# A change to a kernel

A Trainium2 kernel in raw Bass. Each change is traced through the code before it is run; then its result is given, and at the end why.

## The inputs

From the reference program:

~~~python
D_MODEL = 2048
BATCH = 1
SEQ = 256
DEPTH = 2
N_MIXERS = 2
N_RET_LAYERS = (DEPTH + 1) // 2
N_POOL_LAYERS = DEPTH // 2
EPS = 1e-6
N_RET_HEADS = 8
RET_QK_DIM = D_MODEL
RET_V_DIM = 2 * D_MODEL
RET_HEAD_QK = RET_QK_DIM // N_RET_HEADS
RET_HEAD_V = RET_V_DIM // N_RET_HEADS
RET_GATE_DIM = RET_V_DIM
RET_IN_COLS = 2 * RET_QK_DIM + RET_V_DIM + RET_GATE_DIM
RET_CHUNK = 128
ROPE_BASE = 10000.0
POOL_WIDTH = 2 * D_MODEL
POOL_WINDOWS = (2, 4, 8, 16)
POOL_GROUPS = len(POOL_WINDOWS)
POOL_GROUP_DIM = POOL_WIDTH // POOL_GROUPS
DEPTH_2 = 1
CHUNK = 64
PLE_DIM = 256
DN_HEADS = 16
DN_HEAD_DIM = 128
DN_WIDTH = DN_HEADS * DN_HEAD_DIM
SHORT_CONV = 4
CONV_CH = D_MODEL
CONV_KERNEL = 31
N_BRANCHES = 2
IN_SIZES = (3 * DN_WIDTH,
            DN_WIDTH,
            DN_HEADS,
            DN_HEADS,
            2 * CONV_CH,
            CONV_CH,
            N_BRANCHES * D_MODEL)
IN_COLS = sum(IN_SIZES)
_drawn_inputs = setup_inputs
def setup_inputs(seed=0):
    out = dict(first_inputs(seed))
    for name, value in second_inputs(seed + 1).items():
        if name != "x":
            out[name + "_2"] = value
    return out
def setup_inputs(seed=0):
    import zlib
    import numpy as np
    out = dict(_drawn_inputs(seed))
    spreads = {}
    factors = {'pool_b_grp': 8.0, 'b_gate_2': 8.0, 'b_dw_2': 3.751, 'ln_g_2': 2.978, 'ln_b_2': 8.0}
    for name, (base, spread) in spreads.items():
        noise = np.random.default_rng([zlib.crc32(name.encode()), seed]).standard_normal(out[name].shape)
        drawn = base * np.exp(spread * noise) if base else spread * noise
        out[name] = __import__('jax').numpy.asarray(drawn.astype(out[name].dtype))
    for name, factor in factors.items():
        out[name] = (out[name] * factor).astype(out[name].dtype)
    return out
~~~

## The kernel

This version passes the check below. Parts that the changes do not touch are left out, as marked.

~~~python
from contextlib import ExitStack
import concourse.bass as bass
import numpy as np
from concourse import mybir
F32 = mybir.dt.float32
F32R = mybir.dt.float32r
ALU = mybir.AluOpType
ACT = mybir.ActivationFunctionType
AX = mybir.AxisListType
P = 128
SEQ = 256
NT = SEQ // P
DM = 2048
EPS = 1e-6
NB = 512
QT = NB // P
KPC = 2
RING = 4
K16 = DM // (KPC * P)
K32 = 2 * K16
RET_HEADS = 8
RET_QK = DM // RET_HEADS
HALF = RET_QK // 2
RET_V = 2 * DM
POOL_WINDOWS = (2, 4, 8, 16)
GROUPS = len(POOL_WINDOWS)
GDIM = 2 * DM // GROUPS
DN_HEADS = 16
HG = 4
TAPS = 4
# ... lines 31 to 37 stand in the diff
R_PER, R_N = 3 * K16, RET_HEADS
RO_PER, RO_N = 2 * K32, 2
P_PER, P_N = 4 * K16 + 2 * (GDIM // (KPC * P)), GROUPS
D_PER, D_N = 4 * K16, 4
G_PER, G_N = 5 * K16, 4
Y_PER, Y_N = 2 * K16, 4
O_PER, O_N = 2 * K16, 2
E_PER = 4
R_AT = 0
RO_AT = R_AT + R_PER * R_N
P_AT = RO_AT + RO_PER * RO_N
PO_AT = P_AT + P_PER * P_N
D_AT = PO_AT + RO_PER * RO_N
G_AT = D_AT + D_PER * D_N
Y_AT = G_AT + G_PER * G_N
O_AT = Y_AT + Y_PER * Y_N
E_AT = O_AT + O_PER * O_N
PG_AT = E_AT + E_PER
CHUNKS = PG_AT + O_PER * O_N
LN_AT = 14
C_RN = 0
C_GN = C_RN + 16
C_PN = C_GN + 32
# ... lines 61 to 70 left out
def build(nc, dram):
    with ExitStack() as outer:
# ... lines 73 to 270 left out
        def _(sp):
# ... lines 272 to 281 left out
            with sp.Fori(1, (D_AT + 2 * RING) // RING) as i:
# ... lines 283 to 289 left out
            def delta_dma(i, first):
                q = i * (D_PER // RING) + (D_AT // RING + 2)
                for j in range(D_PER):
# ... lines 293 to 314 left out
                    if j == LV - 4:
# ... lines 316 to 319 left out
                    if j == LV - 3:
# ... lines 321 to 326 left out
            with sp.Fori(1, D_N) as i:
                delta_dma(i, False)
            with sp.Fori(G_AT // RING + 2, CHUNKS // RING) as i:
# ... lines 330 to 337 left out
        def _(pool):
# ... lines 339 to 350 left out
            with pool.Fori(0, R_N) as i:
# ... lines 352 to 362 left out
            with pool.Fori(1, P_N) as i:
# ... lines 364 to 410 left out
            for i in range(D_N):
# ... lines 412 to 422 left out
            pool.wait_ge(tri_ps, D_N * TRI)
# ... lines 424 to 426 left out
            out_scale(D_N - 1)
            with pool.Fori(1, 2 * G_N) as i:
# ... lines 429 to 437 left out
        def _(act):
# ... lines 439 to 475 left out
            def head(i, first):
                q = i * (R_PER // RING) + R_AT // RING
                for j in range(R_PER):
                    split_hi(q, j + RING)
                    if first and j in (1, 3):
                        norm1((j + 3) // 2)
                    if first and j == 4:
                        for b in range(4):
                            squares(M_N1, b, quarter(H, b), XS[:, :, b * NB:(b + 1) * NB])
                    if not first and j == 1:
                        head_tail(i - 1)
                    if j == 11:
                        act.wait_ge(qkT_ps, i + 1)
                        nc.scalar.copy(qkT[:].rearrange("p a h n -> p (a h n)"),
                                       PS[:, 6:8].rearrange("p b n -> p (b n)")).then_inc(qkT_sb, 1)
                    if j == 15:
                        done(act, q, j)
                        act.wait_ge(row_rstd, M_N1 + 1)
                        by_token(vH, 2, ACT.Copy, M_N1, v_sb)
                    if j == 16:
                        act.wait_ge(sT_sb, i * 3 + 1)
                        nc.scalar.copy(sTH[:], sT).then_inc(v_sb, 1)
# ... lines 498 to 504 stand in the diff
                for j in range(K32):
                    split_hi(q, j + RING)
                    if b == 0 and j == 1:
                        head_tail(R_N - 1)
                    if b and j == 2:
                        t_split_hi(T_N2 + b - 1, aH, 4 * (b - 1), lambda c: C_PN + 4 * (b - 1) + c)
                act.wait_ge(h_out, 2 + b + 1)
                squares(M_N2, b, quarter(H, b), junk[:, 0])
            def group(i, first):
                q = i * (P_PER // RING) + P_AT // RING
                for j in range(P_PER):
                    split_hi(q, j + RING)
                    if j == 1:
                        if first:
                            t_split_hi(T_N2 + 3, aH, 12, lambda c: C_PN + 12 + c)
                        else:
                            group_tail(i - 1, 1)
                    if j in (7, 15):
                        done(act, q, j)
                        b = j // 8
                        act.wait_ge(row_rstd, M_N2 + 1)
                        by_token(pUH[:, :, b * NB:(b + 1) * NB], 2 * b, ACT.Copy, M_N2, pu_sb)
                    if j == 16:
                        act.wait_ge(pm_in, i * 16 + 16)
                        nc.scalar.copy(pMH[:], pM[:]).then_inc(pu_sb, 1)
                    if j == 19:
                        for b in range(4):
                            act.wait_ge(mix_ps, i * 4 + (b + 1))
                            nc.scalar.copy(mH[:, 2 * b:2 * b + 2].rearrange("p a n -> p (a n)"),
                                           PS[:, 4 + b]).then_inc(mix_hi, 1)
                    if j in (23, 31):
                        done(act, q, j)
                        b = j // 8 - 2
                        by_token(pZ[:, :, b * NB:(b + 1) * NB], 2 * b, ACT.Silu, M_N2, pz_sb)
                    if j == 38:
                        group_tail(i, 0)
# ... lines 541 to 547 stand in the diff
                for j in range(K32 - 1):
                    split_hi(q, j + RING)
                    if b == 0 and j == 1:
                        group_tail(P_N - 1, 1)
                if b < 3:
                    split_hi(q, K32 - 1 + RING)
                act.wait_ge(h_out, 2 + 4 + b + 1)
                squares(M_FN, b, quarter(H, b), junk[:, 0])
                act.wait_ge(fn_t2, b + 1)
                squares(M_N3, b, quarter(H if b < 3 else XS, b), junk[:, 1])
            split_hi(q, K32 - 1 + RING)
            def norm3(u):
                t_split_hi(T_N3 + u, aH, 4 * u, lambda c: C_PRE + 4 * u + c, 6 - 2 * (u % 2))
            norm3(0)
            norm3(1)
            def decays():
                act.wait_ge(ad_sb, 1)
                nc.scalar.activation(beta[:], PS[:, 5, 0:64].rearrange("p (t n) -> p t n", t=NT)[:, :, 0:DN_HEADS],
                                     ACT.Sigmoid).then_inc(beta_sb, 1)
                nc.scalar.activation(sp1[:], ad[:], ACT.Abs).then_inc(sp_a, 1)
                act.wait_ge(sp_a, 1)
                nc.scalar.activation(sp1[:], sp1[:], ACT.Exp, scale=-1.0).then_inc(sp_a, 1)
                act.wait_ge(sp_a, 2)
# ... lines 571 to 575 left out
            def delta_late(i, n):
                if n == LV:
                    act.wait_ge(tri_ps, i * TRI + M1)
                    act.wait_ge(sqn_sb, i * 2 + 2)
                    nc.scalar.copy(even_blocks(flat(gm)), even_blocks(PS[:, 4:6])).then_inc(m1_sb, 1)
                if n == LV + 2:
                    act.wait_ge(tri_ps, i * TRI + M2)
                    nc.scalar.copy(low(gm), PS[:, 4:6].rearrange("p t (h n) -> p (t h) n", n=P)[:, :, 0:P // 2]
                                   ).then_inc(m1_sb, 1)
                    act.wait_ge(tri_ps, i * TRI + UP)
                    nc.scalar.copy(iU[:].rearrange("p t h n -> p (t h n)"), PS[:, 6:8].rearrange("p b n -> p (b n)")).then_inc(iu_sb, 1)
                if n == LV + 4:
                    act.wait_ge(rec_ps, i * REC + VN0)
                    nc.scalar.copy(vn[:, 0].rearrange("p h n -> p (h n)"), PS[:, 7]).then_inc(rec_sb, 1)
                if n == LV + 5:
                    act.wait_ge(rec_ps, i * REC + ST)
                    nc.scalar.copy(st.rearrange("p h n -> p (h n)"), PS[:, 4]).then_inc(rec_sb, 1)
                if n == LV + 6:
                    act.wait_ge(rec_ps, i * REC + R1)
                    for h in range(HG):
                        nc.scalar.activation(o[:, 1, h], heads(6)[:, 0, h], ACT.Copy,
                                             scale=scalar_of(ecum, i, 1, h)).then_inc(o1_sb, 1)
                    nc.scalar.copy(oD[:, 0], PS[:, 7]).then_inc(o1_sb, 1)
                if n == LV + 7:
                    act.wait_ge(rec_ps, i * REC + VN1)
                    nc.scalar.copy(vn[:, 1].rearrange("p h n -> p (h n)"), PS[:, 4]).then_inc(rec_sb, 1)
                if n == LV + 9:
                    act.wait_ge(o1s_sb, i + 1)
                    nc.scalar.activation(qk[:].rearrange("p t h n -> p t (h n)"), oD[:], ACT.Square).then_inc(osq_sb, 1)
                if n == LV + 14:
                    t_split_hi(i + T_D, oaH, i * QT, lambda c: C_DN)
# ... lines 607 to 610 left out
            def delta(i, first):
                q = i * (D_PER // RING) + D_AT // RING
                for j in range(D_PER):
# ... lines 614 to 625 left out
                    delta_late(i, j)
                    if not first:
                        delta_late(i - 1, j + D_PER)
# ... lines 629 to 635 left out
                    if first and j == 10:
                        act.wait_ge(ba_ps, 3)
                        nc.scalar.copy(cum[:].rearrange("p t h -> p (t h)"), PS[:, 4, 0:NT * DN_HEADS]).then_inc(cum_sb, 1)
                        nc.scalar.copy(cumT[:], PS[0:2 * DN_HEADS, 4, P:2 * P]).then_inc(cum_sb, 1)
                        act.wait_ge(cum_sb, 3)
                        nc.scalar.activation(ecum[:], cum[:], ACT.Exp).then_inc(cum_sb, 1)
                    if j == (11 if first else 8):
                        act.wait_ge(dt_sub, i + 1)
                        nc.scalar.activation(dT[:], dT[:], ACT.Exp).then_inc(dt_sb, 1)
                    if j in (10, 20, 27):
                        y = (j - 9) // 9
                        act.wait_ge(conv_tap, i * 36 + 12 * (y + 1))
                        nc.scalar.activation(kqv[:, y], yD[:], ACT.Silu).then_inc(kqv_sb, 1)
                    if j in (15, 23):
                        done(act, q, j)
                        conv_first(i, j // 8)
                    if j == 12:
                        act.wait_ge(k_ps, i + 1)
                        nc.scalar.activation(gm[:].rearrange("p t h n -> p t (h n)"), PS[:, 6:8], ACT.Square).then_inc(sq_sb, 1)
                    if j == 21:
                        act.wait_ge(q_ps, i + 1)
                        nc.scalar.activation(gm[:].rearrange("p t h n -> p t (h n)"), PS[:, 4:6], ACT.Square).then_inc(sq_sb, 1)
# ... lines 658 to 664 stand in the diff
                for j in range(G_PER):
                    split_hi(q, j + RING)
                    if first:
                        delta_late(D_N - 1, j + D_PER)
                    if j == 15:
                        done(act, q, j)
                        nc.scalar.activation(sg[:], PS[:, 2:4], ACT.Sigmoid).then_inc(sgb_sb, 1)
                    if j == 23:
                        done(act, q, j)
                        nc.scalar.activation(zbT[:, bass.ds(i * QT, QT)].rearrange("p c n -> p (c n)"),
                                             PS[:, 4:6].rearrange("p b n -> p (b n)"), ACT.Silu).then_inc(zb_sb, 1)
                    if j == 31:
# ... lines 677 to 683 stand in the diff
                to = (sg, sg1)[b % 2]
                nc.scalar.activation(to[:], to[:], ACT.Sigmoid).then_inc(gb_sb, 1)
            def branch_tail(b):
                t_split_hi(b + T_Y, oaH, b * QT, None, 2 * b)
            for j in range(8 * K16):
                split_hi(Y_AT // RING, j + RING)
                if j == LN_AT:
                    for u in range(4):
                        act.wait_ge(uc_sb, u + 1)
                        if u > 1:
                            act.wait_ge(usq_ps, u - 1)
                        nc.scalar.activation(ln_tmp[u % 2], uT[:, 4 * u:4 * u + 4].rearrange("p c n -> p (c n)"),
                                             ACT.Square).then_inc(usq_sb, 1)
                if j == LN_AT + 4:
                    act.wait_ge(mean_sb, 2)
                    nc.scalar.activation(rln[:], rln[:], ACT.Sqrt).then_inc(std_sb, 1)
                if LN_AT + 6 <= j < LN_AT + 14 and j % 2 == 0:
                    u = (j - LN_AT) // 2 - 3
                    act.wait_ge(un_sb, u + 1)
                    for c in range(QT):
                        k = 4 * u + c
                        nc.scalar.activation(uT[:, k], uT[:, k], ACT.Silu, scale=cols[:, C_LNG + k:C_LNG + k + 1],
# ... lines 706 to 750 left out
        def _(dve):
# ... lines 752 to 793 left out
            def head(i, first):
# ... lines 795 to 820 left out
                            ins = nc.vector.scalar_tensor_tensor(out=vL[:, t], in0=PS[:, 2 + t],
                                                                 scalar=rstd[:, M_N1, t:t + 1],
                                                                 in1=vH[:, t].bitcast(F32), op0=ALU.mult,
                                                                 op1=ALU.subtract)
                        ins.then_inc(sT_sb, 1)
                    if j == 16:
                        dve.wait_ge(v_sb, i * 2 + 2)
                        nc.vector.tensor_tensor(sTL[:], sT, sTH[:].bitcast(F32), ALU.subtract).then_inc(sT_sb, 1)
                    if j == 19:
                        dve.wait_ge(o_ps, i + 1)
                        for t in range(NT):
                            nc.vector.bn_stats(bst[:, t], PS[:, 6 + t]).then_inc(bst_done, 1)
                        dve.wait_ge(bst_done, i * (2 * NT) + NT)
                        nc.vector.memset(carrier[:], 0.0)
                        for t in range(NT):
                            nc.vector.bn_aggr(mv[:, t], bst[:, t]).then_inc(bst_done, 1)
                    if j == 20:
                        dve.wait_ge(rrs_done, i * 2 + 2)
                        dve.wait_ge(bst_done, i * (2 * NT) + 2 * NT)
                        for t in range(NT):
                            nc.vector.tensor_scalar(oR[:, t], PS[:, 6 + t], mv[:, t, 0:1], rrs[:, t:t + 1],
                                                    ALU.subtract, ALU.mult).then_inc(on_sb, 1)
                dve.wait_ge(z_sb, i + 1)
# ... lines 844 to 850 stand in the diff
                for j in range(K32):
                    split_lo(q, j + RING)
                    if b == 0 and j == 1:
                        head_tail(R_N - 1)
                    if b and j == 2:
                        t_split_lo(T_N2 + b - 1, aH, aL, 4 * (b - 1), lambda c: C_PN + 4 * (b - 1) + c)
                done(dve, q, K32 - 1)
                nc.vector.tensor_tensor(quarter(H, b), PS[:, 2 * (b % 2):2 * (b % 2) + 2], quarter(H, b),
                                        ALU.add).then_inc(h_out, 1)
            row_total(M_N2)
            def group_tail(i, w):
                t_split_lo(i * 2 + (T_P + w), oH, oL, i * 8 + 4 * w, lambda c: i * 8 + (C_PS + 4 * w + c))
            def group(i, first):
                q = i * (P_PER // RING) + P_AT // RING
                for j in range(P_PER):
                    split_lo(q, j + RING)
                    if j == 1:
                        if first:
                            t_split_lo(T_N2 + 3, aH, aL, 12, lambda c: C_PN + 12 + c)
                        else:
                            group_tail(i - 1, 1)
                    if j in (7, 15):
                        b = j // 8
# ... lines 874 to 880 left out
                    if j == 19:
                        for b in range(4):
                            dve.wait_ge(mix_hi, i * 4 + (b + 1))
                            nc.vector.tensor_tensor(mL[:, 2 * b:2 * b + 2].rearrange("p a n -> p (a n)"), PS[:, 4 + b],
                                                    mH[:, 2 * b:2 * b + 2].rearrange("p a n -> p (a n)").bitcast(F32),
                                                    ALU.subtract).then_inc(mix_lo, 1)
                    if j in (35, 39):
                        w = (j - 35) // 4
                        done(dve, q, j)
                        if w == 0:
                            dve.wait_ge(pb_in, i * 16 + 16)
                        dve.wait_ge(t_ps, i * 4 + (T_P + w) * 2)
                        for t in range(NT):
                            ins = nc.vector.scalar_tensor_tensor(out=mz[:, t], in0=PS[:, 2 * w + t],
                                                                 scalar=cols[:, bass.ds(i * NT + (C_WIN + t), 1)],
                                                                 in1=pB[:, w * NB:(w + 1) * NB], op0=ALU.mult,
                                                                 op1=ALU.add)
                        ins.then_inc(mz_add, 1)
                        dve.wait_ge(pz_sb, i * 2 + (w + 1))
                        dve.wait_ge(mz_add, i * 2 + (w + 1))
                        nc.vector.tensor_tensor(mz[:], mz[:], pZ[:, :, w * NB:(w + 1) * NB], ALU.mult).then_inc(mz_sb, 1)
                    if j == 38:
# ... lines 903 to 909 stand in the diff
                for j in range(K32 - 1):
                    split_lo(q, j + RING)
                    if b == 0 and j == 1:
                        group_tail(P_N - 1, 1)
                if b < 3:
                    split_lo(q, K32 - 1 + RING)
                done(dve, q, K32 - 1)
                nc.vector.tensor_tensor(quarter(H, b), PS[:, 2 * (b % 2):2 * (b % 2) + 2], quarter(H, b),
                                        ALU.add).then_inc(h_out, 1)
                dve.wait_ge(row_in, 16)
                if b < 3:
                    dve.wait_ge(row_sq[M_FN], NT * (b + 1))
                else:
                    dve.wait_ge(h_out, 2 + 4 + 4)
                nc.vector.tensor_tensor(quarter(H if b < 3 else XS, b), quarter(H, b),
                                        row[:, b * NB:(b + 1) * NB][:, None, :].to_broadcast([P, NT, NB]),
                                        ALU.mult).then_inc(fn_t2, 1)
            row_total(M_FN)
            row_total(M_N3)
            dve.wait_ge(fn_t2, 4)
            nc.vector.tensor_copy(quarter(H, 3), quarter(XS, 3)).then_inc(fn_t2, 1)
            split_lo(q, K32 - 1 + RING)
# ... lines 932 to 964 left out
            def delta_late(i, n):
                if n == LV - 1:
                    dve.wait_ge(u_in, i * 64 + 64)
                    nc.vector.transpose(iT[:].rearrange("p t h n -> p (t h n)"),
                                        iU[:].rearrange("p t h n -> p (t h n)")).then_inc(t0_sb, 1)
                if n == LV + 1:
                    dve.wait_ge(tri_ps, i * TRI + TU)
                    for b in (0, 2):
                        rows, col = slice((b + 1) * BLK, (b + 2) * BLK), slice(b * BLK, (b + 1) * BLK)
                        ins = nc.vector.tensor_copy(iT[rows].rearrange("p t h n -> p (t h) n")[:, :, col],
                                                    PS[rows, 4:6].rearrange("p t (h n) -> p (t h) n", n=P)[:, :, col])
                    ins.then_inc(tu_sb, 1)
                if n == LV + 3:
                    dve.wait_ge(tri_ps, i * TRI + FIN)
                    up, right = slice(0, P // 2), slice(P // 2, P)
                    nc.vector.tensor_copy(iU[up].rearrange("p t h n -> p (t h) n")[:, :, right],
                                          PS[up, 4:6].rearrange("p t (h n) -> p (t h) n", n=P)[:, :, right]
                                          ).then_inc(fin_sb, 1)
                if n == LV + 6:
                    dve.wait_ge(rec_ps, i * REC + R1)
                    for h in range(HG):
                        ins = nc.vector.scalar_tensor_tensor(out=vb[:, 1, h], in0=heads(4)[:, 1, h],
                                                             scalar=scalar_of(necum, i, 1, h), in1=vb[:, 1, h],
                                                             op0=ALU.mult, op1=ALU.add)
                    ins.then_inc(vb1_sb, 1)
                if n == LV + 8:
                    dve.wait_ge(rec_ps, i * REC + O1)
                    dve.wait_ge(o1_sb, i * (HG + 1) + (HG + 1))
                    nc.vector.tensor_tensor(oD[:, 1], PS[:, 5], oD[:, 1], ALU.add).then_inc(o1s_sb, 1)
                if n == LV + 9:
                    dve.wait_ge(osq_sb, i + 1)
                    nc.vector.tensor_reduce(oms[:, 0], qk[:], AX.X, ALU.add).then_inc(omean_sb, 1)
                    dve.wait_ge(omean_sb, i * 2 + 1)
                    dve.wait_ge(esq_sb, i + 1)
                    nc.vector.scalar_tensor_tensor(out=oms[:, 1], in0=oms[:, 0], scalar=1.0 / P, in1=esq[:], op0=ALU.mult,
                                                   op1=ALU.add).then_inc(omean_sb, 1)
                if n == LV + 12:
                    dve.wait_ge(ors_sb, i + 1)
                    dve.wait_ge(zd_sb, i + 1)
                    for t in range(NT):
                        for h in range(HG):
                            ins = nc.vector.scalar_tensor_tensor(out=o[:, t, h], in0=o[:, t, h], scalar=oms[:, 2, t, h:h + 1],
                                                                 in1=zD[:, t, h * P:(h + 1) * P], op0=ALU.mult, op1=ALU.mult)
                    ins.then_inc(od_sb, 1)
                if n == LV + 14:
                    t_split_lo(i + T_D, oaH, oaL, i * QT, lambda c: C_DN)
# ... lines 1011 to 1041 left out
            def delta(i, first):
                q = i * (D_PER // RING) + D_AT // RING
                for j in range(D_PER):
# ... lines 1045 to 1055 left out
                    delta_late(i, j)
                    if not first:
                        delta_late(i - 1, j + D_PER)
# ... lines 1059 to 1094 left out
                        dve.wait_ge(ke_sb, i * 2 + 1)
                        for h in range(HG):
                            ins = nc.vector.tensor_scalar(ke[:, h], heads(6)[:, 0, h], ed[:, h:h + 1], None, ALU.mult)
                        ins.then_inc(ke_sb, 1)
                    if 15 <= j <= 17:
                        conv(i, 1, j - 14)
                    if j == 21:
                        norms(i, 1)
                        dve.wait_ge(qk_ps, i + 1)
                        for t in range(NT):
                            for h in range(HG):
                                ins = nc.vector.scalar_tensor_tensor(out=qk[:, t, h], in0=heads(6)[:, t, h],
                                                                     scalar=en[:, 0, t, h:h + 1], in1=dT[:, t, h],
                                                                     op0=ALU.mult, op1=ALU.mult)
                        ins.then_inc(qk_sb, 1)
                    if 23 <= j <= 25:
                        conv(i, 2, j - 22)
                    if j == 28:
                        dve.wait_ge(v_ps, i + 1)
                        dve.wait_ge(gk_sb, i + 1)
                        for t in range(NT):
                            for h in range(HG):
# ... lines 1117 to 1123 stand in the diff
                for c in range(QT):
                    w = wl[:, c * LONG + k:c * LONG + k + 1]
                    if k == 0:
                        nc.vector.tensor_scalar(yl[:, c], up[:, c, 0:SEQ], w,
                                                cols[:, bass.ds(i * QT + (C_BDW + c), 1)], ALU.mult,
                                                ALU.add).then_inc(long_tap[c], 1)
                        continue
                    dve.wait_ge(long_tap[c], i * LONG + k)
                    to = yl[:, c] if k < LONG - 1 else uT[:, bass.ds(i * QT + c, 1)].rearrange("p a n -> p (a n)")
                    nc.vector.scalar_tensor_tensor(out=to, in0=up[:, c, k:k + SEQ], scalar=w, in1=yl[:, c],
                                                   op0=ALU.mult, op1=ALU.add).then_inc(long_tap[c], 1)
            OWN = 20
            def gated(i, first):
                q = i * (G_PER // RING) + G_AT // RING
                k = OWN
                for j in range(2 * K16):
                    split_lo(q, j + RING)
                    if first:
                        delta_late(D_N - 1, j + D_PER)
                    while not first and k < LONG and (k - OWN) * 14 < (j + 1) * (LONG - OWN):
                        tap(i - 1, k)
                        k += 1
                done(dve, q, 2 * K16 - 1)
                dve.wait_ge(sgb_sb, i + 1)
                if not first:
                    dve.wait_ge(long_tap[QT - 1], i * LONG)
                nc.vector.tensor_tensor(up[:, :, LONG - 1:], PS[:, 0:2].rearrange("p b (c n) -> p (b c) n", c=2),
                                        sg[:].rearrange("p t (x n) -> p (t x) n", x=2), ALU.mult).then_inc(g_read, 1)
                dve.wait_ge(g_in, 16)
                nc.vector.tensor_copy(wl[:], wdw[:, bass.ds(i * (QT * LONG), QT * LONG)]).then_inc(wl_set, 1)
                dve.wait_ge(g_read, i * 3 + 4)
                dve.wait_ge(const_set, 4)
                dve.wait_ge(wl_set, i + 1)
# ... lines 1157 to 1162 stand in the diff
                        dve.sem_inc(g_read, 1)
                    while k < OWN and k * (G_PER - 2 * K16) < (j - 2 * K16 + 1) * OWN:
                        tap(i, k)
                        k += 1
                done(dve, q, G_PER - 1)
# ... lines 1168 to 1174 stand in the diff
                dve.wait_ge(t_ps, b * 2 + T_Y * 2)
                nc.vector.tensor_tensor(yl2, PS[:, bank:bank + 2], gate[:], ALU.mult).then_inc(yt_sb, 1)
                dve.wait_ge(yt_sb, b + 1)
                nc.vector.tensor_tensor(yl2, yl2, mx[:, :, bass.ds(b * NB, NB)], ALU.add).then_inc(ym_sb, 1)
            def branch_tail(b):
                t_split_lo(b + T_Y, oaH, oaL, b * QT, None, 2 * b)
            k = OWN
            for j in range(8 * K16):
                split_lo(Y_AT // RING, j + RING)
                while k < LONG and (k - OWN) * (LN_AT - 1) < (j + 1) * (LONG - OWN):
                    tap(G_N - 1, k)
                    k += 1
                if j == LN_AT:
                    dve.wait_ge(mean_ps, 1)
                    nc.vector.tensor_scalar(mean[:], PS[:, 6, 0:SEQ], 1.0 / DM, None, ALU.mult).then_inc(mean_sb, 1)
                    dve.wait_ge(mean_sb, 1)
                    for u in range(4):
                        nc.vector.tensor_tensor(uT[:, 4 * u:4 * u + 4], uT[:, 4 * u:4 * u + 4],
                                                mean[:, None, :].to_broadcast([P, 4, SEQ]), ALU.subtract).then_inc(uc_sb, 1)
                if j == LN_AT + 3:
                    dve.wait_ge(usq_ps, 4)
                    nc.vector.tensor_scalar(rln[:], PS[:, 7, 0:SEQ], 1.0 / DM, EPS, ALU.mult, ALU.add).then_inc(mean_sb, 1)
# ... lines 1197 to 1220 left out
                if j in (LN_AT + 1, LN_AT + 2):
                    b = j - LN_AT - 1
                    done(dve, Y_AT // RING, b * K16 + K16 - 1)
                    add_bias(2 * b, (sg, sg1)[b], G_N + b)
                if j > 4 * K16 and j % K16 == 0:
# ... lines 1226 to 1228 left out
                    if b < 2:
                        add_bias(2 * b + 4, (sg, sg1)[b], G_N + 2 + b)
# ... lines 1231 to 1290 left out
        def _(pe):
# ... lines 1292 to 1335 left out
            def head(i, first):
                q = i * (R_PER // RING) + R_AT // RING
                for j in range(R_PER):
# ... lines 1339 to 1347 left out
                        if first:
                            pe.wait_ge(t_lo, T_R * QT)
                        else:
                            pe.wait_ge(t_lo, i * QT + T_R * QT)
                        for e in range(4):
                            for t in range(NT):
                                at = (e % 2) * SEQ + t * P
                                ins = nc.tensor.transpose(PS[:, 6 + e // 2, at:at + P], roped[:, t, e // 2, e % 2], ident)
                        ins.then_inc(qkT_ps, 1)
                    if j == 15:
                        pe.wait_ge(qkT_sb, i + 1)
                        for h in range(2):
                            mm(PS[:, 6, 0:SEQ], qkT[:, 1, h, 0:P], qkT[:, 0, h, :], start=h == 0, stop=h == 1,
                               skip_group_check=True)
                            ins = mm(PS[:, 6, SEQ:3 * P], qkT[:, 1, h, P:SEQ], qkT[:, 0, h, P:SEQ], start=False,
                                     stop=h == 1, skip_group_check=True)
                        ins.then_inc(sT_ps, 1)
                    if j == 19:
                        pe.wait_ge(sT_sb, i * 3 + 3)
                        for bank, at, t, first_t in ((6, 0, 0, True), (7, P, 0, True), (7, SEQ, 1, False)):
                            key = slice(at, at + P)
                            mm(PS[:, bank], sTH[:, key], vH[:, t], start=first_t, stop=False)
                            mm(PS[:, bank], sTH[:, key], vL[:, t], start=False, stop=False)
# ... lines 1371 to 1377 stand in the diff
                pe.wait_ge(h_out, b + 1)
                for j in range(K32):
                    if b == 0 and j == K32 - 2:
                        pe.wait_ge(t_lo, (T_R + R_N) * QT)
                    chunk_a(q, j, j * KPC, oH, oL, 2 * (b % 2), j == K32 - 1)
                    if b == 0 and j == 1:
                        head_tail(R_N - 1)
                    if b and j == 2:
                        pe.wait_ge(h_out, 2 + b)
                        pe.wait_ge(t_lo, (T_N2 + b - 1) * QT)
                        transpose_tiles(quarter(H, b - 1))
            def group(i, first):
                q = i * (P_PER // RING) + P_AT // RING
                for j in range(4 * K16):
                    b = j // K16
                    if j == 16 or j == 24:
                        pe.wait_ge(pu_lo, i * 2 + (b - 1))
                    if first and j == 6:
                        pe.wait_ge(t_lo, (T_N2 + 4) * QT)
                    chunk_a(q, j, (j % K16) * KPC, aH, aL, 2 * (b % 2), j % K16 == K16 - 1)
                    if j == 1:
                        if first:
# ... lines 1400 to 1402 left out
                        else:
                            group_tail(i - 1, 1)
                    if j == 19:
                        pe.wait_ge(pu_lo, i * 2 + 2)
                        pe.wait_ge(pu_sb, i * 3 + 3)
                        for c in range(8):
                            out, ch = half(4, c), slice(c * P, (c + 1) * P)
                            mm(out, pUH[:, 0, ch], pMH[:, 0:SEQ], start=c % 2 == 0, stop=False, skip_group_check=True)
                            mm(out, pUL[:, 0, ch], pMH[:, 0:SEQ], start=False, stop=False, skip_group_check=True)
                            mm(out[:, P:], pUH[:, 1, ch], pMH[:, SEQ:], start=False, stop=False, skip_group_check=True)
                            ins = mm(out[:, P:], pUL[:, 1, ch], pMH[:, SEQ:], start=False, stop=True,
                                     skip_group_check=True)
                            if c % 2:
                                ins.then_inc(mix_ps, 1)
                pe.wait_ge(mix_lo, i * 4 + 4)
                for w in range(2):
                    pe.wait_ge(pz_sb, i * 2 + (w + 1))
                    for k in range(4):
                        chunk_a(q, 4 * K16 + 4 * w + k, k * KPC, mH, mL, 2 * w, k == 3)
                        if w == 1 and k == 2:
                            group_tail(i, 0)
            def group_tail(i, w):
                pe.wait_ge(mz_sb, i * 2 + (w + 1))
# ... lines 1426 to 1432 stand in the diff
                pe.wait_ge(h_out, 4 + b + 1)
                for j in range(K32):
                    if b == 0 and j == K32 - 2:
                        pe.wait_ge(t_lo, (T_P + 8) * QT)
                    chunk_a(q, j, j * KPC, oH, oL, 2 * (b % 2), j == K32 - 1)
                    if b == 0 and j == 1:
                        group_tail(P_N - 1, 1)
            def norm3(u):
                spread(T_N3, u, XS, rows_sb, NT * (u + 1))
            norm3(0)
            norm3(1)
            def by_head(bank, lhsT, rhs, tiles=range(NT), rows=slice(0, P), at=0, width=P):
                for n, t in enumerate(tiles):
                    for h in range(HG):
                        ins = mm(PS[rows, bank + n, h * P + at:h * P + at + width], lhsT(t, h), rhs(t, h), start=h == 0,
                                 stop=True, skip_group_check=True)
                return ins
            def turn(bank, src):
                for t in range(NT):
                    for h in range(HG):
                        ins = nc.tensor.transpose(PS[:, bank + t, h * P:(h + 1) * P], src(t, h), ident)
                return ins
            def delta_late(i, n):
                low, right = slice(0, P // 2), slice(P // 2, P)
                if n == LV:
# ... lines 1458 to 1465 left out
                if n == LV + 1:
# ... lines 1467 to 1473 left out
                if n == LV + 2:
# ... lines 1475 to 1478 left out
                if n == LV + 3:
# ... lines 1480 to 1483 left out
                if n == LV + 4:
                    pe.wait_ge(fin_sb, i + 1)
                    by_head(7, lambda t, h: iU[:, t, h], lambda t, h: vb[:, t, h], [0]).then_inc(rec_ps, 1)
                if n == LV + 5:
                    pe.wait_ge(rec_sb, i * 3 + 1)
                    by_head(4, lambda t, h: ke[:, h], lambda t, h: vn[:, t, h], [0]).then_inc(rec_ps, 1)
                if n == LV + 6:
# ... lines 1491 to 1494 left out
                if n == LV + 7:
                    pe.wait_ge(vb1_sb, i + 1)
                    by_head(4, lambda t, h: iU[:, t, h], lambda t, h: vb[:, t, h], [1]).then_inc(rec_ps, 1)
                if n == LV + 8:
                    pe.wait_ge(rec_sb, i * 3 + 3)
                    by_head(5, lambda t, h: qk[:, t, h], lambda t, h: vn[:, t, h], [1]).then_inc(rec_ps, 1)
                if n == LV + 14:
                    pe.wait_ge(od_sb, i + 1)
                    transpose_tiles(oD)
            def delta(i, first):
                q = i * (D_PER // RING) + D_AT // RING
                for j in range(D_PER):
# ... lines 1507 to 1521 left out
                    delta_late(i, j)
                    if not first and j + D_PER < LV + 14:
                        delta_late(i - 1, j + D_PER)
# ... lines 1525 to 1554 left out
                        if first:
                            pe.wait_ge(dt_sub, 1)
                        else:
                            pe.wait_ge(o1_sb, i * (HG + 1))
                            pe.wait_ge(o1s_sb, i)
                        turn(6, lambda t, h: kqv[:, 0, h, t * P:(t + 1) * P]).then_inc(k_ps, 1)
                        by_head(4, lambda t, h: kqv[:, 0, h, t * P:(t + 1) * P],
                                lambda t, h: kqv[:, 0, h, t * P:(t + 1) * P]).then_inc(a_ps, 1)
                    if not first and j + D_PER == LV + 14:
                        pe.wait_ge(ke_sb, i * 2 + 2)
                        delta_late(i - 1, j + D_PER)
                    if j == 21:
                        pe.wait_ge(kqv_sb, i * 3 + 2)
                        pe.wait_ge(a_sb, i + 1)
                        if first:
                            pe.wait_ge(ke_sb, 2)
                        else:
                            pe.wait_ge(t_lo, i * QT + T_D * QT)
                        turn(4, lambda t, h: kqv[:, 1, h, t * P:(t + 1) * P]).then_inc(q_ps, 1)
                        by_head(6, lambda t, h: kqv[:, 0, h, t * P:(t + 1) * P],
                                lambda t, h: kqv[:, 1, h, t * P:(t + 1) * P]).then_inc(qk_ps, 1)
                    if j == 28:
                        pe.wait_ge(kqv_sb, i * 3 + 3)
# ... lines 1578 to 1584 stand in the diff
                for j in range(G_PER):
                    b, k, last = j // K16, (j % K16) * KPC, j % K16 == K16 - 1
                    if k == 0:
                        if b < 2:
                            pe.wait_ge(g_read, i * 3 + (2 + b))
                            if first:
                                pe.wait_ge(*((zd_sb, D_N) if b else (conv_tap, D_N * 36)))
                        if b == 2:
                            pe.wait_ge(zb_sb, i + 1)
                            if first:
                                pe.wait_ge(o1s_sb, D_N)
                        if b == 3:
                            pe.wait_ge(g_read, i * 3 + 4)
                            if first:
                                pe.wait_ge(t_lo, (T_D + D_N) * QT)
                    if b < 3:
                        chunk_b(q, j, k, 2 * b, last)
                    elif b == 3:
                        chunk_a(q, j, k, aH, aL, 0, last)
                    else:
                        chunk_a(q, j, k, oaH, oaL, 2, last)
# ... lines 1606 to 1612 stand in the diff
                transpose_tiles(yl2, 2 * b)
            q = Y_AT // RING
            for j in range(8 * K16):
                b, k, last = j // K16, (j % K16) * KPC, j % K16 == K16 - 1
                if k == 0:
                    if b < 2:
                        pe.wait_ge(g_read, G_N * 3 + (2 + b))
                    elif b == 2:
                        pe.wait_ge(zb_sb, G_N + 1)
                    elif b == 3:
                        pe.wait_ge(mean_sb, 2)
                    else:
                        pe.wait_ge(gate_add, G_N + (b - 3))
                    if b == 4:
                        pe.wait_ge(ub_lo, 4)
                if b < 4:
                    chunk_a(q, j, k, aH, aL, 2 * b, last)
                else:
                    chunk_a(q, j, k, ubH, ubL, 2 * (b - 4), last)
                if j == LN_AT - 1:
                    for c in range(QT):
                        pe.wait_ge(long_tap[c], G_N * LONG)
                    for n in range(16):
# ... lines 1636 to 1775 left out
~~~

## The check

Each version is built for the chip and then run in the instruction-level simulator with its race detector on. The run must end, and the outputs must be finite and agree with the reference within bounds. A version can fail by a data race, a semaphore race, a deadlock, NaN or inf, wrong values, a read of memory that it has not written, or a refusal by the build. The simulator fills memory that was never written with NaN and refuses most reads of bytes that still belong to an earlier tile.

## Change 1, to the kernel above

~~~diff
--- before.py
+++ after.py
@@ -31,7 +31,7 @@
 LONG = 31
 BLK = 32
 ROWS = BLK // 4
-LV = 33
+LV = 34
 TRI, REC = 5, 5
 M1, TU, M2, UP, FIN = range(1, TRI + 1)
 VN0, ST, R1, VN1, O1 = range(1, REC + 1)
@@ -498,7 +498,7 @@
                 done(act, q, R_PER - 1)
                 by_token(zR, 4, ACT.Silu, M_N1, z_sb)
             head(0, True)
-            with act.Fori(1, R_N) as i:
+            for i in range(1, R_N):
                 head(i, False)
             for b in range(4):
                 q = (RO_AT + b * K32) // RING
@@ -541,7 +541,7 @@
             def group_tail(i, w):
                 t_split_hi(i * 2 + (T_P + w), oH, i * 8 + 4 * w, lambda c: i * 8 + (C_PS + 4 * w + c))
             group(0, True)
-            with act.Fori(1, P_N) as i:
+            for i in range(1, P_N):
                 group(i, False)
             for b in range(4):
                 q = (PO_AT + b * K32) // RING
@@ -658,7 +658,7 @@
                 done(act, q, D_PER - 1)
                 nc.scalar.activation(zD[:], PS[:, 2:4], ACT.Silu).then_inc(zd_sb, 1)
             delta(0, True)
-            with act.Fori(1, D_N) as i:
+            for i in range(1, D_N):
                 delta(i, False)
             def gated(i, first):
                 q = i * (G_PER // RING) + G_AT // RING
@@ -677,7 +677,7 @@
                         act.wait_ge(gate_add, i + 1)
                         nc.scalar.activation(sg[:], sg[:], ACT.Sigmoid).then_inc(ga_sb, 1)
             gated(0, True)
-            with act.Fori(1, G_N) as i:
+            for i in range(1, G_N):
                 gated(i, False)
             def gate_b(b):
                 act.wait_ge(gate_add, b + (G_N + 1))
@@ -844,7 +844,7 @@
                 dve.wait_ge(on_sb, i * NT + NT)
                 nc.vector.tensor_tensor(oR[:], oR[:], zR[:], ALU.mult).then_inc(oz_sb, 1)
             head(0, True)
-            with dve.Fori(1, R_N) as i:
+            for i in range(1, R_N):
                 head(i, False)
             for b in range(4):
                 q = (RO_AT + b * K32) // RING
@@ -903,7 +903,7 @@
                         group_tail(i, 0)
                 dve.sem_inc(pb_used, 1)
             group(0, True)
-            with dve.Fori(1, P_N) as i:
+            for i in range(1, P_N):
                 group(i, False)
             for b in range(4):
                 q = (PO_AT + b * K32) // RING
@@ -1117,7 +1117,7 @@
                                 ins = nc.vector.tensor_scalar(vb[:, t, h], heads(6)[:, t, h], gk[:, t, h:h + 1], None, ALU.mult)
                         ins.then_inc(vb_sb, 1)
             delta(0, True)
-            with dve.Fori(1, D_N) as i:
+            for i in range(1, D_N):
                 delta(i, False)
             dve.sem_inc(g_read, 3)
             def tap(i, k):
@@ -1157,6 +1157,8 @@
                 k = 0
                 for j in range(2 * K16, G_PER):
                     split_lo(q, j + RING)
+                    if first:
+                        delta_late(D_N - 1, j + D_PER)
                     if j == 31:
                         done(dve, q, j)
                         add_bias(0, sg, i)
@@ -1168,7 +1170,7 @@
                 dve.wait_ge(ga_sb, i + 1)
                 nc.vector.tensor_tensor(mx[:, :, bass.ds(i * NB, NB)], PS[:, 2:4], sg[:], ALU.mult).then_inc(g_read, 1)
             gated(0, True)
-            with dve.Fori(1, G_N) as i:
+            for i in range(1, G_N):
                 gated(i, False)
             def join(b, bank, gate):
                 dve.wait_ge(gb_sb, b + 1)
@@ -1371,7 +1373,7 @@
                             ins = mm(PS[:, bank], sTL[:, key], vH[:, t], start=False, stop=bank == 6 or t == 1)
                         ins.then_inc(o_ps, 1)
             head(0, True)
-            with pe.Fori(1, R_N) as i:
+            for i in range(1, R_N):
                 head(i, False)
             for b in range(4):
                 q = (RO_AT + b * K32) // RING
@@ -1426,7 +1428,7 @@
                 pe.wait_ge(t_lo, i * (2 * QT) + (T_P + w) * QT)
                 transpose_tiles(mz)
             group(0, True)
-            with pe.Fori(1, P_N) as i:
+            for i in range(1, P_N):
                 group(i, False)
             for b in range(4):
                 q = (PO_AT + b * K32) // RING
@@ -1578,7 +1580,7 @@
                         pe.wait_ge(qk_sb, i + 1)
                         turn(6, lambda t, h: kqv[:, 2, h, t * P:(t + 1) * P]).then_inc(v_ps, 1)
             delta(0, True)
-            with pe.Fori(1, D_N) as i:
+            for i in range(1, D_N):
                 delta(i, False)
             def gated(i, first):
                 q = i * (G_PER // RING) + G_AT // RING
@@ -1606,7 +1608,7 @@
                     if first:
                         delta_late(D_N - 1, j + D_PER)
             gated(0, True)
-            with pe.Fori(1, G_N) as i:
+            for i in range(1, G_N):
                 gated(i, False)
             def branch_tail(b):
                 pe.wait_ge(ym_sb, b + 1)
~~~

### Trace

1. Diff, in order.
   - `LV` goes from 33 to 34, so every `n == LV + k` stage of `delta_late`, and `j == LV - 4` and `j == LV - 3` on sync, come one chunk later. This touches banks 4 to 7, `oD`, `qk`, `gm`, `iU`, `vn`, `oaH`/`oaL` and semaphores `tri_ps`, `rec_ps`, `o1s_sb`, `od_sb`, `t_ps`, `t_lo`.
   - ACT: the `head`, `group`, `delta` and `gated` loops become Python loops.
   - DVE: the same four loops.
   - DVE `gated`: the second loop gains `if first: delta_late(D_N - 1, j + D_PER)`.
   - PE: the same four loops. The `Fori` loops on sync and GpSimd stay.

2. Constants: `K16` = 2048/256 = 8, `K32` = 16, `D_PER` = 32, `G_PER` = 40, `R_PER` = 24, `R_N` = 8, and `P_N`, `D_N`, `G_N` = 4. All Python loops run from 1, as the `Fori` loops did, with the same upper bounds.

3. Does a body need a register index? `head(0, True)`, `group(0, True)`, `delta(0, True)` and `gated(0, True)` already pass plain ints through the same `bass.ds(i * ...)` and `wait_ge` expressions. The `not first` arms add `delta_late(i - 1, ...)`, and `delta_late(D_N - 1, ...)` already takes an int. `join(b)` uses `bass.ds(b * NB, NB)` with an int. `q` stays an int through `//`. Wait values for i = 1, 2 and the last trip are the same numbers: `qkT_ps` 2, 3, 8, for example. The lambdas close over `i`, but each such function has its own parameter `i`, so a later trip cannot rebind it. Unrolling leaves each queue's order alone.

4. Does a stage drop off the end of a loop? Inside `delta`, `delta_late(i, j)` sees n = 0..31. The smallest printed stage is `LV - 1` = 33, so none fires there, as before. `delta_late(i - 1, j + D_PER)` sees 32..63 and covers 33 (j = 1) to 48 (j = 16). On sync, `LV - 4` = 30 and `LV - 3` = 31 still lie below `D_PER` = 32. The last one fits with nothing to spare.

5. In `gated`, first trip, ACT and PE run j = 0..39, so n = 32..71, and n = 48 falls at j = 16. The first DVE loop has `range(2 * K16)`, so n = 32..47: under 34 the stage `LV + 14` = 48 would be missed, and PE at b = 3 would wait on `t_lo, (T_D + D_N) * QT` for ever. The added line starts at j = 16, n = 48, and meets exactly that stage. Values 49..71 match no printed DVE stage, and none is met twice.

6. Can the three engines lock at j = 16 of `gated`? Before its second loop DVE runs `done(dve, q, 15)` and `wait_ge(sgb_sb, 1)`. PE reaches chunk 15 without needing n = 48. ACT issues the sigmoid at j = 15, ahead of its own j = 16 transpose split. DVE's write of `up` makes `g_read` 3 + 1 = 4, which meets its own `wait_ge(g_read, 4)`. PE at j = 16 waits for `zb_sb` 1 and for `o1s_sb` 4, then issues chunk 16, then waits for `od_sb` 4. DVE gave `o1s_sb` at n = 42 (j = 10) and `od_sb` at n = 46 (j = 14), both before the second loop. PE's b = 3 wait is at j = 24, after DVE's j = 16. The gated cycle is absent on the printed lines.

7. Do the moved stages collide with gated PSUM work? Chunks use banks 0, 2 and 4, each as a pair. Pair 4 starts at j = 16 behind `o1s_sb` 4. VN1 in bank 4 is copied by ACT before `rec_sb` reaches i*3+3, which PE awaits before O1; bank 5 of O1 is read by the op that increments `o1s_sb`. The late transposes' default bank is not shown in `transpose_tiles`. The delta code points to 6: before them PE waits for `ke_sb`, whose ops read `heads(6)`, and the later `by_head(6, ...)` is preceded by the `t_lo` wait.

8. Middle trip, i = 2 of `delta`. Late stages of i = 1: M1 at j = 2, UP at 4, VN0 at 6, ST at 7, R1 at 8, VN1 at 9, O1 at 10, square at 11, `od_sb` at 14, transpose at 16. ACT overwrites `kqv[:, 0]` at j = 10. Could R1 still be reading it? PE's R1 lines are left out, but ACT waits `rec_ps` at R1 in its own j = 8, before j = 10, so that order still holds.

9. `gm` is overwritten by ACT at j = 12. `low(gm)` is copied at j = 4, and ACT passes `rec_ps` VN0 at j = 6; PE's later stage follows `fin_sb`, which comes after FIN, so the printed triangular products are over. `qk` is squared into by ACT at j = 11 after `o1s_sb`, so after PE's O1 read; DVE rewrites `qk` at j = 21, after its own reduction at j = 11, and other completions intervene.

10. The k block on PE waits for `o1_sb` i*5 and `o1s_sb` i. Its j is left out. It needs `kqv_sb` work from ACT's j = 10, and the printed order in the body puts `delta_late(i - 1, ...)` first, so even at j = 10 PE's O1 (n = 42) precedes it. On DVE, n = 42 also comes at j = 10, before any j = 11 work. No inversion appears.

11. At j = 16, PE's special arm fires by `j + D_PER == LV + 14`, and the general arm stops at `< LV + 14`, so there is one transpose. It waits for `ke_sb` i*2+2; DVE must have issued `ke` before its blocking `t_split_lo`. That split was at j = 15 in the passing version and is now at j = 16, later in DVE's order, so `ke` precedes it more easily. After it come `conv(i, 1, 2)` at 16 and `conv(i, 1, 3)` at 17. ACT needs those taps at j = 20, and the q block needs `t_lo` at j = 21. All are later.

12. Two places cannot be read. Buffer aliases in the left-out allocation matter, since `up` and `sg` are now written before the last `oD` transpose is split; nothing printed lays them over `oD` or `oaH`. The hidden non-first decay work around j = 5..8 may use banks 4 to 7. These raise doubt but show no fault.

13. Weighing: the riskiest new order is DVE's n = 48 stage after the `up` write, closed by the added `delta_late(D_N - 1, j + D_PER)` and by `od_sb` at j = 14. The shift is consistent on the three compute engines and on sync. The forecast is that the version will pass, with remaining doubt in hidden aliases and the hidden decay block.

Verdict before the run: it passes the check (chance of passing: 70 in 100).

### Result

The version passed the check. It also gave the right result on a Trainium2 chip.

## Why change 1 passed

A near version deadlocked:

~~~text
DeadlockException: Deadlock detected!
simulate(): machine quiescent with 18 timeline(s) still parked — deadlock:
  core 0 I-20168: parked on SemWait { wait: SyncWait { sync_type: semaphore, id: 115, ant_name: Some("t_lo"), wait_mode: sem_ge_imm, wait_value: Some(128), wait_reg: None }, receive_overhead_ns: 12 }
  core 0 I-24737: parked on SemWait { wait: SyncWait { sync_type: semaphore, id: 111, ant_name: Some("lo_done"), wait_mode: sem_ge_reg, wait_value: None, wait_reg: Some("SP_tmp_547") }, receive_overhead_ns: 0 }
[cut]
~~~

From that version to this one:

~~~diff
--- before.py
+++ after.py
@@ -1158,4 +1158,6 @@
                 for j in range(2 * K16, G_PER):
                     split_lo(q, j + RING)
+                    if first:
+                        delta_late(D_N - 1, j + D_PER)
                     if j == 31:
                         done(dve, q, j)
~~~

The weak point is the last delta group, whose late stages run inside the first `gated`. With `LV = 34`, `LV + 14` is 48, and `n = j + D_PER` reaches 48 at j = 16. DVE's first gated loop, `for j in range(2 * K16):`, ends at j = 15, n = 47. With `LV` 33 the final stage was 47 and just fitted. The added `delta_late(D_N - 1, j + D_PER)` in `for j in range(2 * K16, G_PER):` starts at exactly n = 48, so DVE issues `t_split_lo(i + T_D, ...)` for i = 3. ACT and PE already cover j = 0 to 39.

The near version differs only by those two lines. DVE's last low split is skipped, so PE's `pe.wait_ge(t_lo, (T_D + D_N) * QT)` before gated chunk 24 is never met. Its message parks a wait on `t_lo` at 128. With `QT` = 4 and `D_N` = 4 that wait is 128 if `T_D` is 28; its definition is left out, so the match is likely. The parked `lo_done` wait, on an `SP_tmp_547` register value, likely follows as the ring stops draining.

The rule comes from the code: a wait needs every stage that feeds it to be issued. The simulator and the chip run both agree for this version.

The trace in hindsight. The forecast was right. Step 5 decided it: n = 48 falls outside DVE's first loop, the added line catches it, and without it PE's `t_lo` wait at b = 3 hangs. The near run shows that hang. Recounted: j = 16 for n = 48, `od_sb` at n = 46 (j = 14), `o1s_sb` at n = 42 (j = 10), sync's `LV - 3` = 31 below 32. Step 7's bank 6 was inferred, as `transpose_tiles` is left out; steps 8 to 11 lean partly on hidden lines, including R1's operands and the j of the k block and of `ke`. The passes leave no sign of the alias and decay doubts of step 12 in the runs made.

To carry over. When a stage offset such as `LV` moves in a software pipeline, recompute the last stage's trip on every engine and check that each engine's loop still calls it there, above all where one engine splits its loop in two.
